# A change to a kernel

A Trainium2 kernel in raw Bass. Each change is traced through the code before it is run; then its result is given, and at the end why.

## The inputs

From the reference program:

~~~python
D_MODEL = 2048
BATCH = 1
SEQ = 256
DEPTH = 2
GRID_W = 64
CTX_LEN = 256
D_MIX = D_MODEL
SGU_WIDTH = D_MIX // 2
SGU_GROUPS = 8
SGU_GROUP_DIM = SGU_WIDTH // SGU_GROUPS
CHUNK = 128
ATTN_WIDTH = D_MIX - SGU_WIDTH
HEAD_DIM = 128
N_Q_HEADS = ATTN_WIDTH // HEAD_DIM
N_KV_HEADS = 2
KV_WIDTH = N_KV_HEADS * HEAD_DIM
Q_BLOCK = 128
ROPE_THETA = 10000.0
EPS = 1e-6
SPLIT_POINTS = (
    SGU_WIDTH,
    2 * SGU_WIDTH,
    3 * SGU_WIDTH,
    3 * SGU_WIDTH + ATTN_WIDTH,
    3 * SGU_WIDTH + ATTN_WIDTH + KV_WIDTH,
    3 * SGU_WIDTH + ATTN_WIDTH + 2 * KV_WIDTH,
)
KV_START = SPLIT_POINTS[3]
KV_END = SPLIT_POINTS[5]
D_IN = SPLIT_POINTS[5] + ATTN_WIDTH
DEPTH_2 = 4
N_MIXERS = 4
N_SSD = (DEPTH_2 + 3) // 4
N_FOX = (DEPTH_2 + 2) // 4
N_MLA = (DEPTH_2 + 1) // 4
N_S5 = DEPTH_2 // 4
ALPHA = (2.0 * DEPTH_2) ** 0.25
BETA = (8.0 * DEPTH_2) ** -0.25
LN_EPS = 1e-5
RMS_EPS = 1e-6
SSD_EXPAND = 2
SSD_D_INNER = SSD_EXPAND * D_MODEL
SSD_HEADDIM = 64
SSD_GROUPS = 8
def setup_inputs(seed=0):
    out = dict(first_inputs(seed))
    for name, value in second_inputs(seed + 1).items():
        if name != "x":
            out[name + "_2"] = value
    return out
def setup_inputs(seed=0):
    import zlib
    import numpy as np
    out = dict(_drawn_inputs(seed))
    spreads = {}
    factors = {'ctx': 5.32,
     'norm_w': 8.0,
     'b_mod': 6.511,
     'b_sgu': 8.0,
     'v_norm_w': 8.0,
     'q_norm_w': 8.0,
     'k_norm_w': 8.0,
     'ssd_conv_b_2': 200.0,
     'ssd_d_2': 200.0,
     'ssd_norm_w_2': 64.0,
     'mla_q_norm_2': 8.0,
     'mla_kv_norm_2': 8.0,
     's5_lambda_re_2': 64.0,
     's5_lambda_im_2': 64.0,
     's5_log_step_2': 64.0,
     's5_b_re_2': 64.0,
     's5_b_im_2': 64.0,
     's5_c_re_2': 64.0,
     's5_c_im_2': 64.0,
     's5_d_2': 8.0,
     's5_w_glu_2': 3.788,
     's5_b_glu_2': 64.0,
     'ssd_a_log_2': 2.813}
    for name, (base, spread) in spreads.items():
        noise = np.random.default_rng([zlib.crc32(name.encode()), seed]).standard_normal(out[name].shape)
        drawn = base * np.exp(spread * noise) if base else spread * noise
        out[name] = jnp.asarray(drawn.astype(out[name].dtype))
    for name, factor in factors.items():
        out[name] = (out[name] * factor).astype(out[name].dtype)
    return out
~~~

## The kernel

This version passes the check below. Parts that the changes do not touch are left out, as marked.

~~~python
import math
from contextlib import ExitStack
from dataclasses import dataclass
from typing import Any, Callable
import numpy as np
import concourse.bass as bass
from concourse import mybir
F32 = mybir.dt.float32
F32R = mybir.dt.float32r
I32 = mybir.dt.int32
ACT = mybir.ActivationFunctionType
ALU = mybir.AluOpType
AX_X = mybir.AxisListType.X
P = 128
D = 2048
KT = D // P
T = 256
TT = 2 * T
# ... lines 19 to 21 left out
CHUNK = 128
N_Q, N_KV = 8, 2
EPS_RMS, EPS_LN = 1e-6, 1e-5
# ... lines 25 to 37 left out
LATE_RING = 4
# ... lines 39 to 50 left out
    ident=P, ones=P, over_d=P, over_512=P, over_128=P, rotate=P, causal=2 * P, keep=3 * P,
# ... lines 52 to 54 left out
    at, out = 0, {}
# ... lines 56 to 62 left out
    def __init__(self, sem, count=0):
        self.sem, self.count = sem, count
# ... lines 65 to 69 left out
    def __init__(self, sem, base):
        self.sem, self.base = sem, base
    def at(self, n):
        return self.base + n
class Order:
    def __init__(self, eng, sem):
        self.eng, self.sem, self.n = eng, sem, 0
    def step(self):
        self.n = self.n + 1
        return self.n
# ... lines 80 to 95 left out
    at, out = 0, {}
# ... lines 97 to 169 left out
    first, out = first_units(), []
# ... lines 171 to 230 left out
def build(nc, ins, out):
    with ExitStack() as ctx:
# ... lines 233 to 246 left out
        norm_root = keep("norm_root", [P, T])
# ... lines 248 to 250 left out
        xT = keep("xT", [P, KT, T])
# ... lines 252 to 255 left out
        def at_work(name, shape, kb, dt=F32):
            return place(name, shape, work_at + int(kb * KB), dt)
# ... lines 258 to 260 left out
        psum_all = ctx.enter_context(nc.psum_tensor("psum_all", [P, 8 * 512], F32))
        psum = [psum_all[:, i * 512:(i + 1) * 512] for i in range(8)]
        def param(name, a=0, b=None):
            lo, hi = PARAM_AT[name]
            return params[:, lo + a:(hi if b is None else lo + b)]
        def const(name, a=0, b=None):
            lo, hi = CONST_AT[name]
            return consts[:, lo + a:(hi if b is None else lo + b)]
# ... lines 269 to 280 left out
        order = {"scalar": Order(nc.scalar, sem("scalar_order")), "vector": Order(nc.vector, sem("vector_order")),
# ... lines 282 to 290 left out
        def signal(name, n):
            if name not in signals:
                signals[name] = Signal(sem(name))
            return signals[name].take(n)
# ... lines 295 to 344 left out
        def flow(blocks, banks=4, late=0, tensor_side=None, scalar_early=None, vector_side=None,
# ... lines 346 to 374 left out
            def multiply(pe, block, tiles, g):
# ... lines 376 to 382 left out
                sums = block.shape(block.bank) if block.shape else block.bank
                for kk in tiles:
# ... lines 385 to 389 left out
                    cols = slice(t * P, (t + 1) * P)
# ... lines 391 to 489 left out
        def prepare_vector(dve):
            wait_inputs(dve)
            ident = const("ident").rearrange("p (g h v) -> p g h v", h=2, v=32)
# ... lines 493 to 529 left out
        def mod_add(dve, layer, p, panel, bank=5, conditions=2):
# ... lines 531 to 533 left out
            bias = param("b_mod", a, a + 16).rearrange("p (h b v) -> p b h v", h=2, v=2)[:, :, :, 0:conditions]
            sums = psum[bank][:, 0:16].rearrange("p (b h v) -> p b h v", h=2, v=2)[:, :, :, 0:conditions]
# ... lines 536 to 579 left out
        def late_add(dve, i):
            p = i // PAIRS
            n = late_conditions(p)
            for m in (2 * i, 2 * i + 1):
# ... lines 584 to 587 left out
                for v in range(n):
                    sums, unit = late_sums[p % 2][v], late_units[:, m % LATE_RING, :]
# ... lines 590 to 624 left out
        def early_scalar(act):
            act.wait_ge(tokens_landed, 32)
            for v, src in enumerate((xT, ctxT)):
# ... lines 628 to 637 left out
                act.activation(norm_root[:, :], psum[0][:, 0:T], ACT.Sqrt, bias=const("eps_rms")).then_inc(early_rooted.sem, 1)
                mod_copy(act, early_rows, v + 1)
            mod_copy(act, early_rows, 3)
        def early_vector(dve):
            ordered = order["vector"]
            mod_add(dve, 0, 0, 0)
            for v, src in enumerate((xT, ctxT)):
                dve.wait_ge(early_rooted.sem, early_rooted.at(v + 1))
                dve.reciprocal(norm_root[:, :], norm_root[:, :]).then_inc(ordered.sem, 1)
# ... lines 647 to 679 left out
        class Affine(Hand):
# ... lines 681 to 685 left out
            def wait_whole(self, eng, i):
                for engine, done in self.whole.items():
                    n = sum(part[2] == engine for pair in self.pairs[:i + 1] for part in pair[1])
                    if n:
                        eng.wait_ge(done.sem, done.at(n))
            def whole_scalar(self, act, i):
                src, parts = self.pairs[i][:2]
                for j, (scale, shift, engine) in enumerate(parts):
                    if engine == "act":
                        act.activation(src[:, j, :], src[:, j, :], ACT.Identity, scale=scale, bias=shift) \
                           .then_inc(self.whole["act"].sem, 1)
            def whole_vector(self, dve, i):
                src, parts = self.pairs[i][:2]
                for j, (scale, shift, engine) in enumerate(parts):
                    if engine == "dve":
                        dve.tensor_scalar(src[:, j, :], src[:, j, :], scale, shift, ALU.mult, ALU.add) \
                           .then_inc(self.whole["dve"].sem, 1)
            def make_high(self, act, i):
                self.wait_whole(act, i)
                act.activation(self.pairs[i][2], self.pairs[i][0], ACT.Copy).then_inc(self.high.sem, 1)
            def make_low(self, dve, i):
                src, _, hi, lo = self.pairs[i]
                self.wait_whole(dve, i)
                dve.wait_ge(self.high.sem, self.high.at(i + 1))
                dve.tensor_tensor(lo, src, hi.bitcast(F32), ALU.subtract).then_inc(self.low.sem, 1)
            def make_parts(self, act, ready, split, out=True):
                n = len(self.pairs)
                for i in range(n):
                    ready(act, i)
                    self.whole_scalar(act, i)
                    if out and i != 1:
                        self.make_high(act, max(i - 1, 0))
                    split(i)
                if out:
                    self.make_high(act, n - 1)
        def pair_of(a, first, k):
            return a[:, (first + k) * T:(first + k + 2) * T].rearrange("p (k t) -> p k t", t=T)
        def tile_of(a, first, k, width, offset):
# ... lines 724 to 763 stand in the diff
                    acc = self.acc[b // 8][:, :]
                    pool.wait_ge(taken["dve"], self.counts[b])
                    n = b - 1 - b // 8
                    if b % 8 > 1:
                        pool.wait_ge(self.added.sem, self.added.at(n))
                    pool.tensor_tensor(acc, acc if b % 8 > 1 else xT[:, b - 1, :], xT[:, b, :], ALU.add) \
                        .then_inc(self.added.sem, 1)
# ... lines 771 to 773 left out
                for n, (to, of, squares) in enumerate(steps.get(r, ()), r - 12):
                    pool.wait_ge(self.squared.sem, self.squared.at(squares))
                    if n:
                        pool.wait_ge(self.squares_added.sem, self.squares_added.at(n))
                    pool.tensor_tensor(to, to, of, ALU.add).then_inc(self.squares_added.sem, 1)
            def square(self, act, a, end):
                act.wait_ge(self.centred.sem, self.centred.at(end))
                act.activation(self.d[:, a:end, :], self.d[:, a:end, :], ACT.Square).then_inc(self.squared.sem, end - a)
# ... lines 782 to 788 stand in the diff
                    self.square(act, *self.at[15])
            def centre(self, dve, a, end):
                dve.wait_ge(self.half_ready.sem, self.half_ready.at(1))
                dve.wait_ge(taken["dve"], self.counts[end - 1])
                dve.tensor_tensor(self.d[:, a:end, :], xT[:, a:end, :],
                                  self.half[:, :].unsqueeze(1).broadcast_to([P, end - a, T]), ALU.subtract) \
                   .then_inc(self.centred.sem, end - a)
# ... lines 796 to 848 stand in the diff
            def wait_tile(self, pe, k):
                pe.wait_ge(self.low.sem, self.low.at(k // 2 + 1))
        class FirstInput(Affine):
            def __init__(self):
                self.affine([(tmp0_both[:, :, k, :], [(mod_col(0, KT + k, v), mod_col(0, k, v), ("act", "dve")[v])
                                                      for v in range(2)], pair_of(act_hi, 0, 2 * k), pair_of(act_lo, 0, 2 * k))
                             for k in range(KT)])
            def begin_scalar(self, act, split):
                self.make_parts(act, lambda act, i: None, lambda i: split(i // 2))
            def begin_vector(self, dve, split):
# ... lines 859 to 866 left out
        class SecondInput(Affine):
            def __init__(self, bank):
                self.sums = psum[bank]
                self.sq = [at_work(f"layer_sq_{s}", [P, 2, T], 70 + 2 * s) for s in range(2)]
                self.root, self.acc = at_work("layer_root", [P, 2, T], 74), at_work("layer_acc", [P, 2, T], 76)
                self.tmp = at_work("layer_tmp", [P, KT, T], 16)
                self.squared, self.summed = signal("tiles_squared", KT), signal("tiles_summed", 1)
                self.added = signal("ln_added", KT - 2)
                self.rooted, self.scaled = signal("tiles_rooted", 1), signal("tiles_scaled", 8)
                self.affine([((ctxT if v else self.tmp)[:, k:k + 2, :],
                              [(mod_col(1, KT + i, v), mod_col(1, i, v), "dve" if v and i % 2 else "act")
                               for i in (k, k + 1)], pair_of(act_hi, v * KT, k), pair_of(act_lo, v * KT, k))
                             for k in range(0, KT, 2) for v in range(2)])
            def square(self, act, b):
                act.wait_ge(taken["dve"], self.counts[b])
                if b >= 2:
                    act.wait_ge(self.added.sem, self.added.at(max(b - 2, 1)))
# ... lines 884 to 886 left out
            def gpsimd(self, pool, r):
                b = r - 1
                if b in range(1, KT - 1):
                    pool.wait_ge(self.squared.sem, self.squared.at(b + 1))
                    if b > 1:
                        pool.wait_ge(self.added.sem, self.added.at(b - 1))
                    pool.tensor_tensor(self.acc[:, :, :], self.acc[:, :, :] if b > 1 else self.sq[0][:, :, :],
                                       self.sq[b % 2][:, :, :], ALU.add).then_inc(self.added.sem, 1)
# ... lines 895 to 897 left out
            def begin_tensor(self, pe):
                pe.wait_ge(self.added.sem, self.added.at(KT - 2))
# ... lines 900 to 904 left out
            def begin_scalar(self, act, split):
                self.square(act, KT - 1)
                act.wait_ge(self.summed.sem, self.summed.at(1))
                act.activation(self.root[:, :, :].rearrange("p v t -> p (v t)"), self.sums, ACT.Sqrt,
                               bias=const("eps_rms")).then_inc(self.rooted.sem, 1)
                def ready(act, i):
                    act.wait_ge(self.scaled.sem, self.scaled.at(i // 4 * 2 + i % 2 + 1))
                self.make_parts(act, ready, lambda i: split(i // 2))
            def begin_vector(self, dve, split):
                ordered = order["vector"]
                dve.wait_ge(self.rooted.sem, self.rooted.at(1))
                dve.reciprocal(self.root[:, :, :], self.root[:, :, :]).then_inc(ordered.sem, 1)
                dve.wait_ge(ordered.sem, ordered.step())
                for c in range(5):
                    for v, (x, y) in enumerate(((xT, self.tmp), (ctxT, ctxT)) if c < 4 else ()):
                        dve.tensor_tensor(y[:, 4 * c:4 * c + 4, :], x[:, 4 * c:4 * c + 4, :],
                                          self.root[:, v, :].unsqueeze(1).broadcast_to([P, 4, T]), ALU.mult) \
                           .then_inc(self.scaled.sem, 1)
                    if c < 4:
                        dve.wait_ge(self.scaled.sem, self.scaled.at(2 * c + 2))
# ... lines 925 to 931 left out
        class Tokens(Hand):
            def __init__(self):
                self.high, self.low = signal("tiles_high", KT), signal("tiles_low", KT)
# ... lines 935 to 953 left out
        class LayerSlots:
            def __init__(self, lead, lag):
                at = self.at = {block: g + lead for g, block in enumerate(LAYER_ORDER)}
                n = self.n_in = len(LAYER_ORDER) + lead
                def by_slot(first, behind):
                    return {at[first, i] + behind: i for i in range(16) if (first, i) in at}
                self.k_stats, self.k_root, self.k_norm = by_slot("k", 1), by_slot("k", 2), by_slot("k", 2)
                self.k_spin, self.k_rope = by_slot("k", 2), by_slot("k", 3)
                self.v_turn, self.v_copy = by_slot("v", 1), by_slot("v", 2)
                self.q_stats, self.q_rope = by_slot("q", 1), by_slot("q", 2)
                self.score, self.maximum = by_slot("q", 2), by_slot("q", 3)
                self.exp = self.normalise = by_slot("q", 3 + lag)
                self.p_turn, self.p_copy = by_slot("q", 3 + 2 * lag), by_slot("q", 4 + 2 * lag)
                self.mix, self.gate = by_slot("q", 4 + 2 * lag), by_slot("q", 5 + 2 * lag)
                self.head_split = by_slot("q", 6 + 2 * lag)
                self.s_turn, self.s_stats = by_slot("vg", 1), by_slot("vg", 2)
                self.s_copy, self.s_mix, self.s_add = by_slot("vg", 3), by_slot("vg", 3), by_slot("vg", 4)
                self.s_gate, self.s_split = by_slot("za", 1), {min(at["za", i] + 2, n): [] for i in range(8)}
                for i in range(8):
                    self.s_split[min(at["za", i] + 2, n)].append(i)
        def layer_flow(layer, before, behind):
# ... lines 975 to 987 left out
            sq, root = at_work(f"qk_sq{layer}", [P, TT], 74), at_work(f"k_root{layer}", [P, TT], 76)
# ... lines 989 to 1002 left out
            H, G = N_Q, SGU_GROUPS
# ... lines 1004 to 1068 left out
                                           probs[0][:, tile, tokens(c)], const("ident"))
# ... lines 1070 to 1072 left out
                        one = pe.transpose(psum[4][:, col:col + P], probs[1][:, tile, tokens(c)], const("ident"))
# ... lines 1074 to 1137 left out
            def exponential(act, h):
# ... lines 1139 to 1142 left out
                for tile in range(2):
                    one = act.activation(probs[0][:, tile, :], psum[2 + tile], ACT.Exp, bias=s[:, 8 + tile:9 + tile],
                                         scale=s[:, tile:tile + 1], accum_out=s[:, 12 + tile:13 + tile])
                for tile in range(2 if not last else 0):
                    one = act.activation(probs[1][:, tile, :], psum[4][:, tile * T:tile * T + T], ACT.Exp,
                                         bias=s[:, 10 + tile:11 + tile], scale=s[:, 2 + tile:3 + tile],
# ... lines 1149 to 1155 left out
            def scalar_early(act, g):
# ... lines 1157 to 1170 left out
                if g in at_slot.q_rope:
# ... lines 1172 to 1175 left out
                    act.activation(stat[h % 2][:, 16:16 + chunks], psum[5][:, T:T + chunks], ACT.Sqrt,
                                   bias=const("eps_rms"), scale=1.0 / P).then_inc(q_rooted.sem, 1)
                if g in at_slot.exp:
                    exponential(act, at_slot.exp[g])
                if g in at_slot.s_copy:
                    i = at_slot.s_copy[g]
                    act.wait_ge(s_rooted.sem, s_rooted.at(i + 1))
                    for c in range(chunks):
                        one = act.activation(vg_t[:, tokens(c)], psum[s_bank][:, tokens(c)], ACT.Copy,
                                             scale=s_stat[:, 8 + c:9 + c])
                    one.then_inc(s_copied.sem, 1)
                if g in at_slot.s_stats:
# ... lines 1188 to 1196 left out
                    act.activation(s_stat[:, 4:4 + chunks], s_stat[:, 0:chunks], ACT.Sqrt, bias=const("eps_rms"),
                                   scale=1.0 / P).then_inc(s_squared.sem, 1)
# ... lines 1199 to 1268 left out
            def s_finish(dve, i):
# ... lines 1270 to 1274 left out
                bias = b_sgu[:, i, :].unsqueeze(1).broadcast_to([P, chunks, CHUNK])
# ... lines 1276 to 1434 left out
        def ssd():
            H, G, HG = SSD_HEADS, SSD_GROUPS, SSD_HEADS // SSD_GROUPS
# ... lines 1437 to 1443 left out
            ys, sq, root = at_work("ssd_y", [P, 4, T], 52), at_work("ssd_sq", [P, 4, T], 56), at_work("ssd_root", [P, T], 60)
# ... lines 1445 to 1457 left out
            soft, ready, turned = signal("dt_soft", 1), signal("decays_ready", 1), signal("decays_turned", 1)
# ... lines 1459 to 1463 left out
            rooted, scaled, high, low = (signal("tiles_" + n, G) for n in ("rooted", "scaled", "high", "low"))
# ... lines 1465 to 1558 left out
            def shift(act, g, part):
                if part == 0:
                    act.wait_ge(seg_landed.sem, seg_landed.at(16 * g + 16))
                for j in ((0, 1, 2), (3, 4, 5), (6, 7))[part]:
                    for k in range(3):
                        s = seg[:, j, k * P:(k + 1) * P]
                        one = act.activation(s, s, ACT.Relu, bias=src_cum[:, g * HG + j, k:k + 1], scale=-1.0)
                one.then_inc(shifted.sem, 1)
# ... lines 1567 to 1633 left out
            def vector_side(dve, slot):
# ... lines 1635 to 1657 left out
                for g in input_at.get(slot, ()):
# ... lines 1659 to 1661 left out
                    for c in range(2):
                        cols = dt_cols[:, c, g * HG:(g + 1) * HG].unsqueeze(2).broadcast_to([P, HG, 64])
# ... lines 1664 to 1671 left out
                for g in scale_at.get(slot, ()):
                    ordered = order["vector"]
                    dve.wait_ge(rooted.sem, rooted.at(g + 1))
                    dve.reciprocal(root[:, :], root[:, :]).then_inc(ordered.sem, 1)
# ... lines 1676 to 1681 left out
                    one.then_inc(scaled.sem, 1)
                for g in split_at.get(slot, ()):
                    dve.wait_ge(high.sem, high.at(g + 1))
                    cols = slice(g % 4 * 4, g % 4 * 4 + 4)
                    dve.tensor_tensor(y_lo[g // 4][:, cols, :], z_place(g)[:, :, :], y_hi[g // 4][:, cols, :].bitcast(F32),
                                      ALU.subtract).then_inc(low.sem, 1)
            def gpsimd_side(pool):
                pool.wait_ge(ready.sem, ready.at(1))
# ... lines 1690 to 1696 left out
            def take_conv(block):
                def take(act, ps):
# ... lines 1699 to 1702 left out
                    act.activation(conv_acc[i % 2][:, :], ps, ACT.Identity, scale=conv_col(block, 3),
                                   bias=param("conv_b", b, b + 1))
# ... lines 1705 to 1712 left out
            def take_dt(act, ps):
                return act.activation(dt_raw[:, :], ps, ACT.Copy)
# ... lines 1715 to 1718 left out
                if kk % 4 == 0:
                    pe.wait_ge(low.sem, low.at(kk // 4 + 1))
            blocks = []
            for kind, n in SSD_ORDER:
                take = take_dt if kind == "dt" else take_z(n) if kind == "z" else take_conv((kind, n))
                blocks.append(Block(KT, T, act_rhs(T), take, wait=None if blocks else tokens_in.wait_tile,
                                    place=len(blocks) % 2))
            blocks += halves_first([Block(2 * KT, T, result, lambda dve, ps, b=b: add_scaled(dve, ps, b), "dve",
                                          None if b else wait_result, place=b % 3, wide=b < KT - 1) for b in range(KT)], SSD_OUT_LEAD)
            norms.append(LayerNorm(0, 6, 7))
            flow(blocks, tensor_side=tensor_side, scalar_early=scalar_early, vector_side=vector_side,
                 gpsimd_side=gpsimd_side, before=tokens_in, behind=norms[0], out_at=n_in + SSD_OUT_LEAD)
        norms = []
        ssd()
        class CausalHeads:
            def __init__(self, name, n, slots, last_slot, z_taken, y, probs, probs_t, stat, held, v_t, v_ready):
                self.n, self.slots, self.z_taken, self.v_t, self.v_ready = n, slots, z_taken, v_t, v_ready
                self.y, self.probs, self.probs_t, self.stat, self.held = y, probs, probs_t, stat, held
                self.y_hi, self.y_lo = (a[:, KT * T:2 * KT * T].rearrange("p (k t) -> p k t", t=T)
                                        for a in (act_hi, act_lo))
                self.maxima, self.exps, self.normed = (signal("head_" + x, n) for x in ("maxima", "exps", "normed"))
                self.p_turned, self.p_copied = signal("head_p_turned", n), signal("head_p_copied", n)
                self.mixed, self.gated = signal("head_mixed", n), signal("head_gated", n)
                self.high, self.low_ready = signal("head_y_high", n), signal("head_y_low", n)
                z_at, mix_at = slots["z"], slots["mix"]
                self.first_held = next(h for h in range(n) if z_at[h] > mix_at[h])
                self.o_held = signal("head_held", n - self.first_held)
                slots["hold"] = {h: mix_at[h] + 1 for h in range(self.first_held, n)}
                slots["gate"], slots["split"] = {}, {}
                for h in range(n):
                    before = slots["gate"][h - 1] if h else 0
                    slots["gate"][h] = min(max(mix_at[h] + 1, z_at[h] + 1, before + 1), last_slot)
                    slots["split"][h] = min(slots["gate"][h] + 1, last_slot)
# ... lines 1752 to 1784 left out
            def copy(self, act, h):
# ... lines 1786 to 1788 left out
                act.activation(self.probs_t[h % 2][:, :], psum[6][:, 0:T + P], ACT.Copy).then_inc(self.p_copied.sem, 1)
            def split_high(self, act, h):
                act.wait_ge(self.gated.sem, self.gated.at(h + 1))
                act.activation(self.y_hi[:, h, :], self.y[:, h, :], ACT.Copy).then_inc(self.high.sem, 1)
# ... lines 1793 to 1804 left out
            def normalise(self, dve, h):
# ... lines 1806 to 1808 left out
                dve.reciprocal(stat[:, 6:8], stat[:, 2:4]).then_inc(ordered.sem, 1)
# ... lines 1810 to 1843 left out
        def fox():
# ... lines 1845 to 1881 left out
                pe.transpose(psum[5][:, P:T], v[:, s, P:T], const("ident")).then_inc(v_turned.sem, 1)
# ... lines 1883 to 1892 left out
            def scalar_early(act, g):
                if g == lead + 1:
# ... lines 1895 to 1898 left out
                    act.activation(e[r, :], e[r, :], ACT.Exp, scale=-1.0).then_inc(soft.sem, 1)
                if g == lead + 4:
                    act.wait_ge(turned.sem, turned.at(1))
                    act.activation(query_cum[:, :, :], psum[7][:, 0:2 * H].rearrange("p (c h) -> p c h", c=2),
                                   ACT.Copy).then_inc(query_ready.sem, 1)
                heads.scalar_steps(act, g)
                for h in heads.heads_at("copy_v", g):
# ... lines 1906 to 1908 left out
                    act.activation(v_t[h % 2][:, :], psum[5][:, 0:T], ACT.Copy).then_inc(v_copied.sem, 1)
            def decays(dve):
# ... lines 1911 to 1915 left out
                dve.tensor_tensor(t[r, :], low[r, :], cum[r, :], ALU.subtract).then_inc(ordered.sem, 1)
# ... lines 1917 to 1959 left out
            def take_f(act, ps):
                return act.activation(x[r, :], ps[r, :], ACT.Identity, bias=param("f_bias")[r, :])
            def take_part(part, h):
                def take(act, ps):
                    if h >= 2:
                        act.wait_ge(v_turned.sem, v_turned.at(h - 1))
                    return act.activation(part[:, h % 2, :], ps, ACT.Copy)
                return take
            def take_z(h):
                return lambda act, ps: act.activation(y[:, h, :], ps, ACT.Silu)
            parts = dict(q=q, k=k, v=v)
            blocks = []
            for name, h in FOX_ORDER:
                take = take_f if name == "f" else take_z(h) if name == "z" else take_part(parts[name], h)
                blocks.append(Block(KT, T, act_rhs(T), take, wait=None if blocks else norms[0].wait_tile, wide=True))
            blocks = halves_first(blocks, lead) + heads.output_blocks()
            norms.append(LayerNorm(1, 4, 5))
            flow(blocks, before=norms[0], behind=norms[1], out_at=n_in, tensor_side=tensor_side, scalar_early=scalar_early, vector_side=vector_side,
                 gpsimd_side=gpsimd_side)
        fox()
        s5_table = [at_work(f"s5_{n}", [P, S5_STATE_TILES], 79.5 + i * 0.25)
                    for i, n in enumerate(("phase", "growth", "co_re", "co_in", "lam_r", "lam_i"))]
        s5_stepped, s5_scaled, s5_waves = signal("s5_stepped", 1), signal("s5_scaled", 1), signal("s5_waves", 1)
        s5_ready = signal("s5_ready", 1)
        s5_step, s5_re, s5_im, s5_t0, s5_t1, s5_t2, s5_t3, s5_half, s5_sine, s5_e1, s5_big = (
            at_work(f"s5c_{n}", [P, S5_STATE_TILES], 8 + 0.25 * i)
            for i, n in enumerate(("step", "re", "im", "t0", "t1", "t2", "t3", "half", "sine", "e1", "big")))
        def s5_coefficients_scalar(act, part):
            if part == 0:
                act.activation(s5_step[:, :], param("log_step"), ACT.Exp).then_inc(s5_stepped.sem, 1)
            else:
# ... lines 1991 to 1993 left out
                act.activation(s5_half[:, :], s5_im[:, :], ACT.Sin, scale=0.5).then_inc(s5_waves.sem, 1)
        def s5_coefficients_vector(dve, part):
            ordered = order["vector"]
            phase, growth, co_re, co_in, lam_r, lam_i = (x[:, :] for x in s5_table)
            step, re, im, t0, t1, t2, t3, half, sine, e1, big = (
# ... lines 1999 to 2028 left out
            else:
# ... lines 2030 to 2044 left out
                dve.reciprocal(t0, t0).then_inc(ordered.sem, 1)
# ... lines 2046 to 2054 left out
        def mla():
# ... lines 2056 to 2063 left out
            root = [at_work(f"mla_root_{n}", [P, T], 59 + n) for n in range(2)]
# ... lines 2065 to 2077 left out
            squared, rooted = signal("tiles_squared", 2), signal("tiles_rooted", 2)
            stats, scaled = signal("tiles_summed", 2), signal("tiles_scaled", 2)
# ... lines 2080 to 2109 left out
            def score(pe, h):
# ... lines 2111 to 2116 left out
                for tile in range(2):
                    cols, nk = slice(tile * P, tile * P + P), P + tile * P
# ... lines 2119 to 2282 left out
            for name, h in MLA_ORDER:
                if name == "lat":
                    blocks.append(Block(KT, T, act_rhs(T), take_into(lat[:, h, :]),
                                        wait=None if blocks else norms[1].wait_tile))
                elif name == "k_pe":
                    blocks.append(Block(KT, T, act_rhs(T), take_into(k_pe[:, :])))
                elif name == "z":
                    blocks.append(Block(KT, T, act_rhs(T), take_z(h)))
                elif name == "q_pe":
                    blocks.append(Block(4, T, latent(0), take_into(q_pe[:, h, :]), wait=wait_latent(0)))
                elif name == "v":
                    blocks.append(Block(8, TT, None, take_values(h), products=multiply_values))
                else:
                    n = 0 if name == "q" else 1
                    blocks.append(Block(4, T, latent(4 * n), take_pair(q if name == "q" else k, h), wait=wait_latent(n)))
            blocks = halves_first(blocks, lead) + heads.output_blocks()
            norms.append(LayerNorm(2, 4, 5))
            flow(blocks, banks=3, before=norms[1], behind=norms[2], out_at=n_in, tensor_side=tensor_side, scalar_early=scalar_early, vector_side=vector_side,
                 gpsimd_side=gpsimd_side)
        mla()
        def s5():
            C = T // 2
            u, z, glu = (at_work(f"s5_{n}", [P, KT, T], 16 * i) for i, n in enumerate(("u", "z", "glu")))
            cos, sin = ([at_work(f"s5_{n}_{s}", [P, 4, C], 32 + 4 * i + 2 * s) for s in range(2)]
                        for i, n in enumerate(("cos", "sin")))
            turn, frac, va, vb, vc, vd, re_c, im_n, re_n, im_c = (
                at_work(f"s5_{n}", [P, 4, C], 40 + 2 * i)
                for i, n in enumerate(("turn", "frac", "va", "vb", "vc", "vd", "re_c", "im_n", "re_n", "im_c")))
            b_re, b_im, c_re, c_im, w_re, w_im, v_re, v_im, co_c, co_s = (
                [at_work(f"s5_{n}_{s}", [P, P], 60 + i + 0.5 * s) for s in range(2)]
                for i, n in enumerate(("b_re", "b_im", "c_re", "c_im", "w_re", "w_im", "v_re", "v_im", "co_c", "co_s")))
# ... lines 2314 to 2343 left out
            def widen(pe, k):
# ... lines 2345 to 2358 left out
                pe.transpose(psum[2][:, 3 * P:4 * P], b_im[s][:, :], const("ident")).then_inc(widened.sem, 1)
# ... lines 2360 to 2411 left out
            def turn_angles(act, k):
                if k:
                    act.wait_ge(fraction.sem, fraction.at(k))
                for q in range(4):
                    last_one = act.activation(turn[:, q, :], const("token")[:, 0:C], ACT.Copy,
                                              scale=phase[:, 4 * k + q:4 * k + q + 1])
# ... lines 2418 to 2542 left out
            def weigh(pool, k):
# ... lines 2544 to 2552 left out
                pool.tensor_tensor(frac[:, :, :], frac[:, :, :], turn[:, :, :], ALU.subtract).then_inc(fraction.sem, 1)
# ... lines 2554 to 2571 left out
                pool.tensor_tensor(co_s[s][:, :], m6[:, :], m7[:, :], ALU.subtract).then_inc(ordered.sem, 1)
# ... lines 2573 to 2579 left out
                pool.tensor_tensor(v_im[s][:, :], m6[:, :], m7[:, :], ALU.subtract).then_inc(weighted.sem, 1)
# ... lines 2581 to 2602 left out
            def wait_out(pe, kk):
                pe.wait_ge(low2.sem, low2.at(kk + 1))
            blocks = [Block(KT, T, act_rhs(T), (take_u if name == "u" else take_z)(k),
                            wait=None if (name, k) != S5_ORDER[0] else norms[2].wait_tile) for name, k in S5_ORDER]
            blocks = halves_first(blocks, lead)
            blocks += halves_first([Block(KT, T, act_rhs(T, first=KT), take_glu(b), wait=wait_y(b) if b in (0, 2) else None,
                                          place=(0, 1, 4, 5)[b] if b < 4 else None) for b in range(KT)], LEAD["s5_glu"])
            blocks += [Block(KT, T, act_rhs(T), lambda dve, ps, b=b: add_scaled(dve, ps, b), "dve",
                             None if b else wait_out, wide=b < KT - 1) for b in range(KT)]
            norms.append(LayerNorm(3, 4, 5, out=False))
            flow(blocks, banks=2, before=norms[2], behind=norms[3], out_at=first_glu + KT, tensor_side=tensor_side, scalar_early=scalar_early, vector_side=vector_side,
                 gpsimd_side=gpsimd_side)
        s5()
        stage(tensor=norms[3].begin_tensor, scalar=lambda act: norms[3].begin_scalar(act, lambda i: None),
              vector=lambda dve: norms[3].begin_vector(dve, lambda i: None))
        @block.sync
        def _(sp):
            load_inputs(sp)
            stream = ins["stream"]
            n = {"split": 0, "early": 0}
            for kind, u in SEQUENCE:
                m = n[kind]
                if kind == "split":
                    if m >= RING:
                        sp.wait_ge(multiplied, m - RING + 1)
                    sp.dma_start(raw[:, m % RING, :], stream[u]).then_inc(landed[m % RING], 16)
                else:
                    if m == EARLY_RING:
                        load_tokens(sp)
                    if m >= EARLY_RING:
                        sp.wait_ge(mod_multiplied, m - EARLY_RING + 1)
# ... lines 2634 to 2640 stand in the diff
def feature_major(v):
    return np.ascontiguousarray(v.reshape(-1, P).T)
def activations(x):
    return np.ascontiguousarray(x.reshape(x.shape[0], -1, P).transpose(2, 1, 0))
def units(w):
    k, n = w.shape
# ... lines 2647 to 2655 left out
def constants():
# ... lines 2657 to 2670 left out
    parts = dict(
        ident=np.eye(P), ones=np.ones((P, P)), over_d=np.full((P, P), 1.0 / D),
# ... lines 2673 to 2676 left out
        eps_ln=col(EPS_LN), half_pi=col(math.pi / 2), token=np.tile(np.arange(T), (P, 1)),
# ... lines 2678 to 2748 left out
~~~

## The check

Each version is built for the chip and then run in the instruction-level simulator with its race detector on. The run must end, and the outputs must be finite and agree with the reference within bounds. A version can fail by a data race, a semaphore race, a deadlock, NaN or inf, wrong values, a read of memory that it has not written, or a refusal by the build. The simulator fills memory that was never written with NaN and refuses most reads of bytes that still belong to an earlier tile.

## Change 1, to the kernel above

~~~diff
--- before.py
+++ after.py
@@ -724,40 +724,55 @@
             at = (first + k) * width + offset
             return a[:, at:at + T]
         class LayerNorm(Affine):
-            def __init__(self, n, mean_bank, var_bank, out=True):
-                self.sums, self.var = [psum[mean_bank][:, i * T:i * T + T] for i in range(2)], psum[var_bank][:, 0:T]
+            PIECES = (0, 1, 12, 13, 14, 15)
+            def __init__(self, n, row_bank, col_bank, out=True):
+                self.sum_row = psum[row_bank][:, 0:T]
+                self.root_row, self.mean_row = (psum[row_bank][:, i * T:i * T + T] for i in range(2))
+                self.sum_cols = psum[col_bank][:, 0:6]
+                self.square_cols = psum[col_bank][:, 8:8 + 2 * len(self.PIECES)].rearrange("p (c j) -> p c j", c=2)
                 self.d = at_work(f"ln_d{n}", [P, KT, T], 0)
-                self.half, self.mean, self.off = (at_work(f"ln_{name}{n}", [P, T], 48 + i)
-                                                  for i, name in enumerate(("half", "mean", "off")))
+                self.half = at_work(f"ln_half{n}", [P, T], 48)
+                self.cols = at_work(f"ln_cols{n}", [P, 32], 49)
                 self.acc = [at_work(f"ln_acc{n}_{i}", [P, T], 51 + i) for i in range(2)]
                 self.added, self.squares_added = signal("ln_added", 13), signal("ln_squares_added", 3)
                 self.half_summed, self.half_ready = signal("ln_half_summed", 1), signal("ln_half_ready", 1)
                 self.centred, self.squared = signal("ln_centred", KT), signal("tiles_squared", KT)
                 self.means, self.vars, self.spread = signal("ln_means", 1), signal("tiles_summed", 1), signal("ln_spread", 1)
                 self.rooted = signal("tiles_rooted", 1)
+                self.mean_ready, self.root_ready = signal("ln_mean_ready", 1), signal("ln_root_ready", 1)
+                self.mean_spread, self.root_spread = signal("ln_mean_spread", 1), signal("ln_root_spread", 1)
                 self.shifted, self.scaled = signal("ln_shifted", KT // 2), signal("tiles_scaled", KT // 2)
                 self.at = {10: (0, 4), 11: (4, 8), 12: (8, 12), 13: (12, 13), 14: (13, 14), 15: (14, 15)}
                 self.affine([(xT[:, k:k + 2, :], [(param("ln_g", n * KT + i, n * KT + i + 1),
-                                                   param("ln_b", n * KT + i, n * KT + i + 1), "act") for i in (k, k + 1)],
+                                                   param("ln_b", n * KT + i, n * KT + i + 1),
+                                                   "dve" if i == 1 else "act") for i in (k, k + 1)],
                               pair_of(act_hi, 0, k), pair_of(act_lo, 0, k)) for k in range(0, KT, 2)])
                 self.out = out
-            def sum(self, pe, half):
-                pe.wait_ge(self.added.sem, self.added.at((7, 13)[half]))
-                one = pe.matmul(self.sums[half], const("over_d"), self.acc[half][:, :], start=True, stop=not half)
-                if not half:
-                    one.then_inc(self.half_summed.sem, 1)
+            def column_sums(self, pe, cols, x):
+                for c in range(2):
+                    one = pe.matmul(cols[c], x[:, c * P:(c + 1) * P], const("over_d", 0, 1), start=True, stop=True)
+                return one
+            def sums_of(self, i):
+                return [self.sum_cols[:, 2 * i + c:2 * i + c + 1] for c in range(2)]
             def sum_squares(self, pe, k):
                 if k < 2:
                     pe.wait_ge(self.squares_added.sem, self.squares_added.at(3))
                 pe.wait_ge(self.squared.sem, self.squared.at(max(k + 1, 12)))
-                return pe.matmul(self.var, const("over_d"), self.d[:, k, :], start=(k == 0), stop=(k == KT - 1))
+                j = self.PIECES.index(k)
+                return self.column_sums(pe, [self.square_cols[:, c, j:j + 1] for c in range(2)], self.d[:, k, :])
             def tensor(self, pe, r):
                 if r == 9:
-                    self.sum(pe, 0)
+                    pe.wait_ge(self.added.sem, self.added.at(7))
+                    pe.matmul(self.sum_row, const("over_d"), self.acc[0][:, :], start=True, stop=True) \
+                      .then_inc(self.half_summed.sem, 1)
+                    self.column_sums(pe, self.sums_of(0), self.acc[0])
+                if r == 14:
+                    for k in (0, 1, 12):
+                        self.sum_squares(pe, k)
                 if r == 15:
-                    self.sum(pe, 1)
-                    for k in (0, 1, 12, 13, 14):
-                        self.sum_squares(pe, k)
+                    pe.wait_ge(self.added.sem, self.added.at(13))
+                    self.column_sums(pe, self.sums_of(1), self.acc[1])
+                    self.sum_squares(pe, 13)
             def gpsimd(self, pool, r):
                 b = r - 1
                 if b in range(1, 8) or b in range(9, KT - 1):
@@ -782,7 +797,7 @@
             def scalar(self, act, r):
                 if r == 10:
                     act.wait_ge(self.half_summed.sem, self.half_summed.at(1))
-                    act.activation(self.half[:, :], self.sums[0], ACT.Copy, scale=2.0).then_inc(self.half_ready.sem, 1)
+                    act.activation(self.half[:, :], self.sum_row, ACT.Copy, scale=2.0).then_inc(self.half_ready.sem, 1)
                 if r - 1 in self.at:
                     self.square(act, *self.at[r - 1])
                 if r == 15:
@@ -796,53 +811,84 @@
             def vector(self, dve, r):
                 if r in self.at:
                     self.centre(dve, *self.at[r])
+            def spread_out(self, pe, row, at):
+                for c in range(2):
+                    one = pe.matmul(row[:, c * P:(c + 1) * P],
+                                    self.cols[:, at + c:at + c + 1].broadcast_to([P, P]), const("ident"),
+                                    start=True, stop=True)
+                return one
             def begin_tensor(self, pe):
                 pe.wait_ge(taken["dve"], self.counts[KT - 1])
-                pe.matmul(self.sums[1], const("over_d"), xT[:, KT - 1, :], start=False, stop=True) \
-                  .then_inc(self.means.sem, 1)
+                self.column_sums(pe, self.sums_of(2), xT[:, KT - 1, :]).then_inc(self.means.sem, 1)
+                self.sum_squares(pe, KT - 2)
                 self.sum_squares(pe, KT - 1).then_inc(self.vars.sem, 1)
+                pe.wait_ge(self.mean_ready.sem, self.mean_ready.at(1))
+                self.spread_out(pe, self.mean_row, 6).then_inc(self.mean_spread.sem, 1)
+                pe.wait_ge(self.root_ready.sem, self.root_ready.at(1))
+                self.spread_out(pe, self.root_row, 18).then_inc(self.root_spread.sem, 1)
             def begin_scalar(self, act, split):
                 self.square(act, KT - 1, KT)
                 act.wait_ge(self.spread.sem, self.spread.at(1))
-                act.activation(norm_root[:, :], norm_root[:, :], ACT.Sqrt, bias=const("eps_ln")).then_inc(self.rooted.sem, 1)
-                def ready(act, p):
-                    act.wait_ge(self.scaled.sem, self.scaled.at(p + 1))
-                self.make_parts(act, ready, split, self.out)
+                act.activation(self.cols[:, 16:18], self.cols[:, 14:16], ACT.Sqrt, bias=const("eps_ln")) \
+                   .then_inc(self.rooted.sem, 1)
+                n = len(self.pairs)
+                for i in range(n):
+                    act.wait_ge(self.scaled.sem, self.scaled.at(i + 1))
+                    self.whole_scalar(act, i)
+                    if self.out and i != 2:
+                        self.make_high(act, i if i < 2 else i - 1)
+                    split(i)
+                if self.out:
+                    self.make_high(act, n - 1)
             def shift(self, dve, p):
                 x = xT[:, 2 * p:2 * p + 2, :]
-                dve.tensor_tensor(x, x, self.mean[:, :].unsqueeze(1).broadcast_to([P, 2, T]), ALU.subtract) \
+                dve.tensor_tensor(x, x, self.mean_row.unsqueeze(1).broadcast_to([P, 2, T]), ALU.subtract) \
                    .then_inc(self.shifted.sem, 1)
             def scale(self, dve, p):
                 x = xT[:, 2 * p:2 * p + 2, :]
                 dve.wait_ge(self.shifted.sem, self.shifted.at(p + 1))
-                dve.tensor_tensor(x, x, norm_root[:, :].unsqueeze(1).broadcast_to([P, 2, T]), ALU.mult) \
+                dve.tensor_tensor(x, x, self.root_row.unsqueeze(1).broadcast_to([P, 2, T]), ALU.mult) \
                    .then_inc(self.scaled.sem, 1)
+            def statistics(self, dve):
+                ordered = order["vector"]
+                c = [self.cols[:, 2 * i:2 * i + 2] for i in range(10)]
+                first, second, third, mean, off, square, spread, var, root, inverse = c
+                dve.wait_ge(self.means.sem, self.means.at(1))
+                dve.tensor_copy(self.cols[:, 0:6], self.sum_cols).then_inc(ordered.sem, 1)
+                dve.wait_ge(ordered.sem, ordered.step())
+                dve.tensor_tensor(mean, first, second, ALU.add).then_inc(ordered.sem, 1)
+                dve.wait_ge(ordered.sem, ordered.step())
+                dve.tensor_tensor(mean, mean, third, ALU.add).then_inc(self.mean_ready.sem, 1)
+                dve.wait_ge(self.mean_ready.sem, self.mean_ready.at(1))
+                dve.scalar_tensor_tensor(out=off, in0=first, scalar=-2.0, in1=mean, op0=ALU.mult, op1=ALU.add) \
+                   .then_inc(ordered.sem, 1)
+                dve.wait_ge(ordered.sem, ordered.step())
+                dve.tensor_tensor(square, off, off, ALU.mult)
+                dve.wait_ge(self.vars.sem, self.vars.at(1))
+                dve.reduce_sum(spread, self.square_cols, AX_X).then_inc(ordered.sem, 1)
+                dve.wait_ge(ordered.sem, ordered.step())
+                dve.tensor_tensor(var, spread, square, ALU.subtract).then_inc(self.spread.sem, 1)
+                dve.wait_ge(self.mean_spread.sem, self.mean_spread.at(1))
+                self.shift(dve, 0)
+                dve.wait_ge(self.rooted.sem, self.rooted.at(1))
+                dve.reciprocal(inverse, root).then_inc(self.root_ready.sem, 1)
+                self.shift(dve, 1)
+                dve.wait_ge(self.root_spread.sem, self.root_spread.at(1))
             def begin_vector(self, dve, split):
-                ordered = order["vector"]
                 self.centre(dve, KT - 1, KT)
-                dve.wait_ge(self.means.sem, self.means.at(1))
-                dve.scalar_tensor_tensor(out=self.mean[:, :], in0=self.half[:, :], scalar=0.5, in1=self.sums[1],
-                                         op0=ALU.mult, op1=ALU.add).then_inc(ordered.sem, 1)
-                dve.wait_ge(ordered.sem, ordered.step())
-                dve.tensor_tensor(self.off[:, :], self.mean[:, :], self.half[:, :], ALU.subtract).then_inc(ordered.sem, 1)
-                dve.wait_ge(ordered.sem, ordered.step())
-                dve.tensor_tensor(self.off[:, :], self.off[:, :], self.off[:, :], ALU.mult).then_inc(ordered.sem, 1)
-                dve.wait_ge(ordered.sem, ordered.step())
-                dve.wait_ge(self.vars.sem, self.vars.at(1))
-                dve.tensor_tensor(norm_root[:, :], self.var, self.off[:, :], ALU.subtract).then_inc(self.spread.sem, 1)
-                for p in range(2):
-                    self.shift(dve, p)
-                dve.wait_ge(self.rooted.sem, self.rooted.at(1))
-                dve.reciprocal(norm_root[:, :], norm_root[:, :]).then_inc(ordered.sem, 1)
-                dve.wait_ge(ordered.sem, ordered.step())
+                self.statistics(dve)
+                lows = {1: 0, 2: 1, 4: 2, 5: 3, 6: 4, 7: 5, 8: 6}
                 pieces = KT // 2
                 for p in range(pieces + 1):
                     if p < pieces:
                         self.scale(dve, p)
+                    if p == 0:
+                        dve.wait_ge(self.scaled.sem, self.scaled.at(1))
+                        self.whole_vector(dve, 0)
                     if p + 2 < pieces:
                         self.shift(dve, p + 2)
-                    if p >= 2 and self.out:
-                        self.make_low(dve, p - 2)
+                    if p in lows and self.out:
+                        self.make_low(dve, lows[p])
                     split(p)
                 if self.out:
                     self.make_low(dve, pieces - 1)
@@ -2634,7 +2680,7 @@
                     sp.dma_start(early[:, m % EARLY_RING, :], stream[u]).then_inc(early_landed[m % EARLY_RING], 16)
                 n[kind] = m + 1
             for c in range(4):
-                sp.wait_ge(norms[3].whole["act"].sem, norms[3].whole["act"].at(4 * c + 4))
+                norms[3].wait_whole(sp, 2 * c + 1)
                 sp.dma_start(out[:, 4 * c:4 * c + 4, :], xT[:, 4 * c:4 * c + 4, :]).then_inc(written, 16)
             sp.wait_ge(written, 64)
             sp.wait_ge(stage_done, 4 * stage_count[0])
~~~

### Trace

**Step 1. The hunks.**
- `__init__`: `sum_row` and `root_row` are both `psum[row_bank][:, 0:256]`; `mean_row` is columns 256:512 of that bank. `sum_cols` is `psum[col_bank][:, 0:6]`; `square_cols` is columns 8:20 viewed [P, 2, 6]. New SBUF `cols` [P, 32] at 49 KB replaces `mean` and `off`. Four new signals. Tile 1 of the affine moves to "dve".
- `column_sums`, `sums_of`, `sum_squares`, `tensor`: one-column matmuls with the data as stationary operand, at r = 9, 14, 15.
- `scalar`: reads `sum_row`.
- `spread_out`, `begin_tensor`: broadcast matmuls against `ident` into `mean_row` and `root_row`.
- `begin_scalar`: Sqrt on `cols`; own loop in place of `make_parts`.
- `shift`, `scale`: second operand now in PSUM.
- `statistics`: new VectorE chain over `cols`.
- `begin_vector`: new `lows` table and `whole_vector(dve, 0)`.
- Final store: `wait_whole` in place of a wait on the "act" count.

**Step 2. Matmul operands and accumulation.** `column_sums` takes lhsT `x[:, c*128:(c+1)*128]` [128, 128] and rhs `const("over_d", 0, 1)` [128, 1]; the output is [128, 1] in PSUM. All use `start=True, stop=True`. The Trainium skill, PSUM — Partial Sum Buffer, states that a first matmul clears the written-bits of the bank but not the data, so columns 0..5 and 8..19 survive each other. `square_cols[:, c, j]` is column 8 + 6c + j. `PIECES.index` covers k = 0, 1, 12 (r = 14), 13 (r = 15), 14 and 15 (`begin_tensor`): all 12 columns are written before `vars`. `spread_out` uses a stationary operand with step 0 along the free dimension; the Trainium skill does not say whether the build accepts that, so it stays an open risk. The product is out[m, n] = cols[n], which is the intended row.

**Step 3. Moved `sum_squares` at r = 14.** It waits for `squares_added.at(3)` and `squared.at(13)`. `n` in the GpSimd hook starts at `r - 12` and numbers the three adds, which stand at r = 12 (one) and r = 13 (two). `squared` reaches 13 in `scalar` at r = 14 (`self.at[13]` = (12, 13)), needing `centred.at(13)` from `vector` at r = 13. Where each hook stands relative to block matmuls is in the left-out `flow` lines, so no cycle can be shown.

**Step 4. PSUM banks.** Row bank: ScalarE reads `sum_row` at r = 10, then increments `half_ready`; `centre` waits on it; VectorE later raises `mean_ready` and `root_ready`, which TensorE waits on before each `spread_out`. That orders the overwrite.

Column bank: in `begin_tensor`, TensorE increments `means` on the last `sums_of(2)` matmul, then runs `sum_squares(14)` and `sum_squares(15)`, writing columns 12, 18, 13, 19 of the same bank. VectorE runs `dve.tensor_copy(self.cols[:, 0:6], self.sum_cols)` after only `means.at(1)`. Nothing orders this read against those writes. The same skill page states that two engines on one bank and quadrant collide even on disjoint columns. `sum_squares(14)` waits for `squared.at(15)`, which ScalarE issued at r = 15, so it can start directly behind `means`. In the old version `sums` and `var` lay in separate banks. This is a bank conflict.

Row bank again: `self.shift(dve, 1)` is issued after `reciprocal(...).then_inc(self.root_ready.sem, 1)` and reads `mean_row` (256:512), while TensorE, released by `root_ready`, writes `root_row` (0:256) of the same bank. `shift(dve, 0)` also carries no wait linking its completion to `root_ready` beyond queue order. The overlap with `shift(dve, 1)` is unordered and close to certain in time.

**Step 5. The `statistics` chain.** Names: first 0:2, second 2:4, third 4:6, mean 6:8, off 8:10, square 10:12, spread 12:14, var 14:16, root 16:18, inverse 18:20; these match `spread_out(…, 6)`, `spread_out(…, 18)` and the Sqrt from 14:16 into 16:18.
- copy, wait, add, wait, add, wait on `mean_ready`, `off`, wait: each read follows a wait on its writer.
- `dve.tensor_tensor(square, off, off, ALU.mult)` has no `then_inc`. The old version had an increment and a wait here. The next instruction, `reduce_sum(spread, …)`, increments `ordered`, the engine waits, and `tensor_tensor(var, spread, square, …)` reads `square`. Is that read ordered? The wait names `reduce_sum` only. The Trainium skill, VectorE: DVE Perf Modes, says a same-engine read after write is stale without a semaphore, and that one intervening op removed this in measurement. So the chip likely gives right values; whether the detector counts the later increment as covering `square` is not shown. The passing `whole_scalar`-like groups with `one.then_inc` on the last member do not prove it. Doubtful, second in rank.
- `ordered` balance: four `then_inc(ordered.sem, 1)` and four `ordered.step()` calls. Counts agree.

**Step 6. Values.** `first` is the sum of tiles 0..7 over D, `half` = 2·first per token, `off` = mean − 2·first, var = E[(x − half)²] − off². `mean` = first + second + third, with `second` from `acc[1]` (tiles 8..14) and `third` from tile 15. This matches the old arithmetic. `reduce_sum` over X folds the six pieces for each c.

**Step 7. Affine loops.** Pair 0 has one "act" and one "dve" part. `wait_whole(i)` waits act 2i + 1 and dve 1.
- ScalarE: `make_high` is called with 0 (i = 0), 1 (i = 1), none (i = 2), 2..6 (i = 3..7), then 7. Eight increments in order.
- `make_high(0)` needs `whole["dve"]` = 1, raised at p = 0 after `scaled.at(1)`; no dependence back on ScalarE.
- VectorE: `make_low(0)` at p = 1 needs high 1 (needs scaled 1). `make_low(1)` at p = 2 needs high 2 (scaled 2). `make_low(2)` at p = 4 needs high 3, issued at i = 3 (scaled 4, done at p = 3). `make_low(6)` at p = 8 needs high 7, i = 7 (scaled 8, p = 7). No cycle here; the waits inside `split` are left out.
- `whole_scalar(0)` writes tile 0 and `whole_vector(0)` tile 1: disjoint.
- `shift` and `scale` each take one PSUM input, which is legal.
- `self.whole` is built in left-out lines; `FirstInput` supplies both engine keys.

**Step 8. Final store.** `wait_whole(sp, 2c + 1)` gives act 3, 7, 11, 15 and dve 1, covering tiles 0..4c + 3. This hunk closes.

**Step 9. Space.** `cols` takes 128 bytes at 49 KB, inside the old `mean` place; PSUM use stays in the two banks passed in.

**Step 10. Weighing.** Three unordered places stand: the copy of `sum_cols` against `sum_squares(14)` and `(15)` in the column bank, met first; the unsignalled `square`; and `shift(dve, 1)` against the `root_row` write. The two bank conflicts have no ordering line on any schedule. A build refusal of the broadcast stationary operand is possible but unsupported. The forecast is a data race in the first LayerNorm.

Verdict before the run: it fails with a data race (chance of passing: 24 in 100).

### Result

The version failed with a data race.

~~~text
PsumBankConflict: PSUM bank conflict (core 0): DVE READ(psum_all) and the earlier PE WRITE(psum_all) both use PSUM bank 7, partitions 0-31, and nothing orders them: the earlier instruction is PE instruction #11728 and engine DVE is only synchronized with PE instructions through #11726.
Prior Instruction I-19505 :  PE Matmult out=[dt.float32@psum_all_set+3602:[[4096, 128], [1, 1]]] in=[dt.float32@consts_50_set+256:[[2180, 128], [1, 1]], dt.float32@ln_d0_11319_set+3712:[[4096, 128], [1, 128]]] start_tensor_calc=True stop_tensor_calc=True tile_size=(128, 128) tile_position=(0, 0) 
Current Instruction I-23451 : DVE TensorCopy wait:S[ln_means]>=1 out=[dt.float32@ln_cols0_11321_set:[[32, 128], [1, 6]]] in=[dt.float32@psum_all_set+3584:[[4096, 128], [1, 6]]]  update:S[vector_order]++1
~~~

## Trying a fix

Step 4 found it: bank 7 is `col_bank`; offset 3602 is column 18, `sum_squares(14)` with c = 1, PE #11728, past the `means` matmul #11726. Those writes must follow the copy, which `mean_ready` covers. Its row-bank finding needs `shift(dve, 1)` ahead of `root_ready`.

~~~diff
--- before.py
+++ after.py
@@ -821,7 +821,7 @@
                 pe.wait_ge(taken["dve"], self.counts[KT - 1])
                 self.column_sums(pe, self.sums_of(2), xT[:, KT - 1, :]).then_inc(self.means.sem, 1)
+                pe.wait_ge(self.mean_ready.sem, self.mean_ready.at(1))
                 self.sum_squares(pe, KT - 2)
                 self.sum_squares(pe, KT - 1).then_inc(self.vars.sem, 1)
-                pe.wait_ge(self.mean_ready.sem, self.mean_ready.at(1))
                 self.spread_out(pe, self.mean_row, 6).then_inc(self.mean_spread.sem, 1)
                 pe.wait_ge(self.root_ready.sem, self.root_ready.at(1))
@@ -871,7 +871,7 @@
                 dve.wait_ge(self.mean_spread.sem, self.mean_spread.at(1))
                 self.shift(dve, 0)
+                self.shift(dve, 1)
                 dve.wait_ge(self.rooted.sem, self.rooted.at(1))
                 dve.reciprocal(inverse, root).then_inc(self.root_ready.sem, 1)
-                self.shift(dve, 1)
                 dve.wait_ge(self.root_spread.sem, self.root_spread.at(1))
             def begin_vector(self, dve, split):
~~~

VectorE raises `mean_ready` after waiting for the copy, and needs only `means` to get there, so the moved wait closes no cycle. Both early shifts now precede the reciprocal whose increment releases the `root_row` write. No count and no space changes. What remains is the unsignalled `square`, which the wait on `reduce_sum` likely covers, and the longer hold on the row bank, whose next users stand in left-out lines. Chance of passing: 77 in 100.

The patched version passed the check.

The run confirms both reorderings together in the simulator; the row-bank hunk was not tested alone, and the version was not run on a chip. It cures the fault by order, giving up the overlap of the column sums of the last squares with the mean and of `shift(dve, 1)` with the write of `root_row`. "needs only `means`" is false: `centre(dve, KT - 1, KT)` runs first and waits for `half_ready` and `taken["dve"]`, neither raised by the moved matmuls.

## Why change 1 failed

The rule is in the message, and the Trainium skill, PSUM — Partial Sum Buffer, agrees: two engines must not access one bank and quadrant at once, even on disjoint columns. On a chip an overlap raises a collision error and the read can return wrong data. The original kernel kept `sums` and `var` in separate banks, and its `shift` read the mean from SBUF.

The trace in hindsight. Step 4 decided it, and its argument on the column bank holds. Its row-bank conflict was not run alone; the patched version orders it by VectorE's queue order ahead of `root_ready`, which the detector accepts. One remark in step 5 is false: `whole_scalar` puts a `then_inc` on every activation, so it is no example of a group signalled only on its last member; the verdict did not rest on it. Step 10 also counts the unsignalled `square` as an unordered place, which the detector does not report in the patched version. That version keeps the broadcast stationary operand doubted in step 2 and the unsignalled `square`, so the build accepts the first and the detector the second. Neither is thereby settled for the chip. It also keeps `sum_squares` at r = 14 and ends, which closes step 3's deadlock question in the simulator. Steps 3 and 7 rested on left-out lines (`flow`, `split`, `self.whole`).

To carry over. When a change packs several matmul results into one PSUM bank, list for each ScalarE or VectorE read of that bank the matmuls issued after the one its semaphore names. Any that write the same bank and quadrant, whatever the columns, need an order against the read (a wait that covers the read, or the read waiting for them), or a different bank or quadrant. The same holds for writes by ScalarE or VectorE, and between those two engines.
